# A change to a kernel

A Trainium2 kernel in Tile. Each change is traced through the code before it is run; then its result is given, and at the end why.

## The inputs

From the reference program:

~~~python
D_MODEL = 1024
BATCH = 1
SEQ = 1024
DEPTH = 1
CHUNK = 64
Q_BLOCK = 128
SB_HEADS = 8
SB_HEAD_DIM = 64
SB_WIDTH = SB_HEADS * SB_HEAD_DIM
DA_HEADS = 4
DA_HEAD_DIM = 64
DA_V_DIM = 2 * DA_HEAD_DIM
DA_QK_WIDTH = DA_HEADS * 2 * DA_HEAD_DIM
DA_V_WIDTH = DA_HEADS * DA_V_DIM
D_FF = 2816
N_SUB = 3
EPS = 1e-6
NEG = -1e30
IN_SIZES = (SB_WIDTH, SB_WIDTH, SB_WIDTH, DA_QK_WIDTH, DA_QK_WIDTH, DA_V_WIDTH, D_MODEL, D_MODEL)
IN_WIDTH = sum(IN_SIZES)
IN_SPLITS = tuple(int(v) for v in np.cumsum(IN_SIZES)[:-1])
kernel_name = "hybrid_stickbreak_diffattn_macaron_block"
_drawn_inputs = setup_inputs
def setup_inputs(seed: int = 0) -> dict:
    key = jax.random.key(seed)
    ks = jax.random.split(key, 24)
    f32 = jnp.float32
    def dense(k, shape, fan_in):
        return jax.random.normal(k, shape, f32) * fan_in ** -0.5
    L, D, F = DEPTH, D_MODEL, D_FF
    return {
        "x": jax.random.normal(ks[0], (BATCH, SEQ, D), f32),
        "c": jax.random.normal(ks[1], (BATCH, D), f32),
        "w_ada": dense(ks[2], (L, D, N_SUB * 3 * D), D),
        "b_ada": 0.01 * jax.random.normal(ks[3], (L, N_SUB * 3 * D), f32),
        "norm_pre": 1.0 + 0.05 * jax.random.normal(ks[4], (L, N_SUB, D), f32),
        "norm_post": 1.0 + 0.05 * jax.random.normal(ks[5], (L, N_SUB, D), f32),
        "ffn1_w_gate": dense(ks[6], (L, D, F), D),
        "ffn1_w_up": dense(ks[7], (L, D, F), D),
        "ffn1_w_down": dense(ks[8], (L, F, D), F),
        "w_in": dense(ks[9], (L, D, IN_WIDTH), D),
        "da_lambda_q1": 0.1 * jax.random.normal(ks[10], (L, DA_HEAD_DIM), f32),
        "da_lambda_k1": 0.1 * jax.random.normal(ks[11], (L, DA_HEAD_DIM), f32),
        "da_lambda_q2": 0.1 * jax.random.normal(ks[12], (L, DA_HEAD_DIM), f32),
        "da_lambda_k2": 0.1 * jax.random.normal(ks[13], (L, DA_HEAD_DIM), f32),
        "da_subln": 1.0 + 0.05 * jax.random.normal(ks[14], (L, DA_V_DIM), f32),
        "w_branch_sb": dense(ks[15], (L, SB_WIDTH, D), SB_WIDTH),
        "w_branch_da": dense(ks[16], (L, DA_V_WIDTH, D), DA_V_WIDTH),
        "w_out": dense(ks[17], (L, D, D), D),
        "ffn2_w_gate": dense(ks[18], (L, D, F), D),
        "ffn2_w_up": dense(ks[19], (L, D, F), D),
        "ffn2_w_down": dense(ks[20], (L, F, D), F),
    }
def setup_inputs(seed=0):
    import zlib
    import numpy as np
    out = dict(_drawn_inputs(seed))
    spreads = {}
    factors = {'b_ada': 3.752,
     'da_lambda_q1': 198.08,
     'da_subln': 3.326,
     'da_lambda_q2': 40.2,
     'da_lambda_k2': 8.0}
    for name, (base, spread) in spreads.items():
        noise = np.random.default_rng([zlib.crc32(name.encode()), seed]).standard_normal(out[name].shape)
        drawn = base * np.exp(spread * noise) if base else spread * noise
        out[name] = __import__('jax').numpy.asarray(drawn.astype(out[name].dtype))
    for name, factor in factors.items():
        out[name] = (out[name] * factor).astype(out[name].dtype)
    return out
~~~

## The kernel

This version passes the check below. Parts that the changes do not touch are left out, as marked.

~~~python
import math
from contextlib import ExitStack
import numpy as np
import concourse.bacc as bacc
import concourse.bass as bass
import concourse.tile as tile
from concourse import mybir
from concourse.bass_utils import run_bass_kernel_spmd
from concourse.masks import make_identity
F32 = mybir.dt.float32
F32R = mybir.dt.float32r
BF16 = mybir.dt.bfloat16
AF = mybir.ActivationFunctionType
ALU = mybir.AluOpType
PSUM = bass.MemoryType.PSUM
DRAM = bass.MemoryType.DRAM
P = 128
D = 1024
S = 1024
NK = D // P
NT = S // P
HALF = 512
DFF = 2816
NFF = DFF // P
EPS = 1e-6
NEG = -1e30
DA_HEADS = 4
HD = 64
LAMBDA_INIT = 0.8 - 0.6 * math.exp(-0.3 * 0)
NPAIR = NFF // 2
ROWS = 4
QT = 13
NFIRST = 3
STEPS = ((6, 8, 10), (0, 3, 6, 9), (1, 3, 5, 7), (2, 6, 9), (2, 5, 8), (4, 6, 8))
STG = 6
SB = 6
WIDE = 4
EXP_LN_TABLE = 6
SCALE = 1.0 / math.sqrt(HD)
def build(ctx, tc, A, out):
    nc = tc.nc
    V, ACT, PE, POOL, SP = nc.vector, nc.scalar, nc.tensor, nc.gpsimd, nc.sync
    const = ctx.enter_context(tc.tile_pool(name="const", bufs=1))
    dram = ctx.enter_context(tc.tile_pool(name="dram", bufs=1, space=DRAM))
    upool = ctx.enter_context(tc.tile_pool(name="upool", bufs=1))
    wpool = ctx.enter_context(tc.tile_pool(name="wpool", bufs=1))
    extra = {}
    mpool = ctx.enter_context(tc.tile_pool(name="mpool", bufs=1))
    ident = const.tile([P, P], F32, name="ident")
    make_identity(nc, ident)
    ones = const.tile([P, P], F32, name="ones")
    V.memset(ones, 1.0)
    colsT = const.tile([P, 128], F32, name="colsT")
    badaT, npreT, npostT = colsT[:, :72], colsT[:, 72:96], colsT[:, 96:120]
    few = const.tile([P, 24], F32, name="few")
    eps, lnb, warm = (few[:, n:n + 1] for n in range(3))
    V.memset(eps, EPS)
    V.memset(lnb, -32.0 * math.log(2.0))
    const.tile([P, 24], F32, name="spare")
    h_dram = [dram.tile([NT, P, D], F32, name=f"h_dram{i}") for i in range(2)]
    def bank_bufs(tag):
        return {"bufs": 6} if tag == "pa" else {}
    c_dram = dram.tile([1, D], F32, name="c_dram")
    def mod_sum(w, c, col, add, scale=1.0):
        return V.tensor_tensor_reduce(out=w, in0=w, in1=c, scale=scale, scalar=add, op0=ALU.mult, op1=ALU.add, accum_out=col)
    def mod_col(mp, j, c, add, scale=None, t=None):
        if t is None:
            t = const.tile([P, NK], F32, name=f"modcol{j}")
        for k in range(NK):
            w = mp.tile([P, D], F32, name="wada", tag="row", bufs=ROWS - 1)
            SP.dma_start(w, A["wada"][j * NK + k])
            mod_sum(w, c, t[:, k:k + 1], add[:, k:k + 1], 1.0 if scale is None else scale[:, k:k + 1])
            yield
        return t
    def pre_cols(i):
        return badaT[:, (3 * i + 1) * NK:(3 * i + 2) * NK], npreT[:, i * NK:(i + 1) * NK]
    def post_cols(i):
        return badaT[:, (3 * i + 2) * NK:(3 * i + 3) * NK], npostT[:, i * NK:(i + 1) * NK]
    def prepare_pre(i):
        add, scale = pre_cols(i)
        return V.scalar_tensor_tensor(add, add, 1.0, scale, ALU.add, ALU.mult)
    def prepare_cols():
        for i in range(3):
            if i > 0:
                prepare_pre(i)
            add, scale = post_cols(i)
            V.tensor_scalar_mul(scale, scale, 1.0 if i == 1 else 0.5)
            V.tensor_mul(add, add, scale)
    def silu_c(mp):
        c = mp.tile([P, D], F32, name="csil", tag="csil")
        SP.dma_start(c, c_dram.broadcast_to([P, D]))
        return c
    def mods(mp, i, c):
        b = yield from mod_col(mp, 3 * i, c, badaT[:, 3 * i * NK:(3 * i + 1) * NK])
        a = yield from mod_col(mp, 3 * i + 1, c, *pre_cols(i))
        ab[i] = a, b
    def mod_gate(mp, i, c):
        wide = mp.tile([P, 32], F32, name=f"gcol{i}", tag="gcol", bufs=1)
        V.memset(wide, 0.0)
        yield from mod_col(mp, 3 * i + 2, c, *post_cols(i), t=wide[:, :NK])
        turned = mp.tile([P, 32], F32, name=f"grow{i}", tag="growT", bufs=1)
        V.transpose(turned, wide)
        row = dram.tile([1, D], F32, name=f"g_dram{i}")
        for b in range(4):
            SP.dma_start(row.rearrange("o (k b c) -> b (o k) c", b=4, c=32)[b], turned[32 * b:32 * b + NK])
        gates[i] = row.broadcast_to([P, D])
    ab, gates = {}, {}
    after = []
    started = []
    made = []
    def split(src, pool=None, tag="ws", bufs=4, eng=V):
        raw = wpool.tile([P, D], F32, name="raw", tag="raw", bufs=2)
        SP.dma_start(raw, src)
        h = (pool or wpool).tile([P, D], F32R, name="wsH", tag=tag + "H", bufs=bufs)
        l = (pool or wpool).tile([P, D], F32R, name="wsL", tag=tag + "L", bufs=bufs)
        made[:] = ACT.copy(h, raw).ins, eng.tensor_sub(l, raw, h.bitcast(F32)).ins
        return h, l
    def rstd_of(src, parts=1):
        junk = mpool.tile([P, D + 64], BF16, name="junk", tag="junk", bufs=1)
        ss = mpool.tile([P, 2], F32, name="ss", tag="ss", bufs=4)
# ... lines 121 to 125 left out
        sq = mpool.tile([P, 1], F32, name="sq", tag="sq", bufs=4)
        ACT.activation(sq, ss[:, 0:1], AF.Sqrt, bias=eps)
        r = mpool.tile([P, 1], F32, name="rs", tag="rs", bufs=4)
        V.reciprocal(r, sq)
        return r
    def u_tile(c, k, half):
        pool = upool if half == 0 else extra["u1"]
        return pool.tile([P, HALF], F32R, name=f"u{c}{k}_{half}", tag=f"u{c}{k}_{half}")
    U, kept = {}, {}
    def pre_norm(src, eng=V):
        r = rstd_of(src)
        if eng is ACT:
            ACT.mul(src, src, r)
        else:
            eng.tensor_scalar_mul(src, src, r)
    def modulate(mp, ps, k, half, ab, mtag="u32", bufs=3, eng=V):
        a, b = ab
        u32 = mp.tile([P, HALF], F32, name="u32", tag=mtag, bufs=bufs)
        ACT.activation(u32, ps, AF.Identity, bias=b[:, k:k + 1], scale=a[:, k:k + 1])
        H, L = u_tile("H", k, half), u_tile("L", k, half)
        V.tensor_copy(H, u32)
        eng.tensor_sub(L, u32, H.bitcast(F32))
        U[k, half] = (H, L)
    def transposed(psum, hn, k, half, tag):
        ps = psum.tile([P, HALF], F32, name="tps", tag=tag, **bank_bufs(tag))
        for q in range(4):
            PE.transpose(ps[:, q * P:(q + 1) * P], hn[4 * half + q][:, k * P:(k + 1) * P], ident)
        return ps
    def transpose_half(mp, psum, hn, half, ab, ks=range(NK), tag="gu", **kw):
        for k in ks:
            modulate(mp, transposed(psum, hn, k, half, tag), k, half, ab, **kw)
            yield
    def mm3(ps, pairs):
        n = len(pairs)
        for i, ((aH, aL), (bH, bL)) in enumerate(pairs):
            PE.matmul(ps, aH, bH, start=i == 0, stop=False)
            PE.matmul(ps, aH, bL, start=False, stop=False)
            PE.matmul(ps, aL, bH, start=False, stop=i == n - 1)
    def wproj(ps, w, half):
        H, L = w
        mm3(ps, [((H[:, k * P:(k + 1) * P], L[:, k * P:(k + 1) * P]), U[k, half]) for k in range(NK)])
    def rstds(pool, srcs):
        n = len(srcs)
        ss = pool.tile([P, 4], F32, name="ss4", tag="ss4", bufs=2)
        for j, src in enumerate(srcs):
            junk = mpool.tile([P, D + 64], BF16, name="junk", tag="junk", bufs=1)
            ACT.activation(junk[:, :D], src, AF.Square, scale=1.0 / 32.0, accum_out=ss[:, j:j + 1])
            yield
        sq = pool.tile([P, 4], F32, name="sq4", tag="sq4", bufs=2)
        ACT.activation(sq[:, :n], ss[:, :n], AF.Sqrt, bias=eps)
        r = pool.tile([P, 4], F32, name="rs4", tag="rs4", bufs=2)
        V.reciprocal(r[:, :n], sq[:, :n])
        return r
    def post_norm_tile(y, g, res, dst, parts=1, tail=False):
        r = rstd_of(y, parts)
        cuts = [slice(0, HALF), slice(HALF, D)] if tail else [slice(0, D)]
        for c in cuts:
            V.scalar_tensor_tensor(y[:, c], y[:, c], r, g[:, c], ALU.mult, ALU.mult)
        for c in cuts:
            V.tensor_add(y[:, c], y[:, c], res[:, c])
            SP.dma_start(dst[:, c], y[:, c])
    def halves(pool, src, tag, bufs, w=HALF, eng=V):
        h = pool.tile([P, w], F32R, name=tag + "H", tag=tag + "H", bufs=bufs)
        l = pool.tile([P, w], F32R, name=tag + "L", tag=tag + "L", bufs=bufs)
        n = src.shape[1]
        h, l = h[:, :n], l[:, :n]
        ACT.copy(h, src)
        eng.tensor_sub(l, src, h.bitcast(F32))
        return h, l
    def take_first(hn, q):
        return V.tensor_sub(hn[q][:, :HALF], hn[4 + q][:, :HALF], hn[q][:, :HALF])
    def half1_blocks(pools, fp, psum, hn, abi, tag, taken=None):
        a, b = abi
        def operands(pool, names):
            for n in names:
                TB[n] = [[pool.tile([P, HALF], F32R, name=f"{n}{hl}", tag=f"{n}{hl}", bufs=4) for _ in range(4)] for hl in "HL"]
        operands(pools[0], ("T2", "B22", "T1"))
        if taken is not hn:
            for q in range(4):
                take_first(hn, q)
        def tile(n):
            return fp.tile([P, HALF], F32, name=n, tag="q", bufs=QT)
        def put(n, j, t):
            h, l = TB[n]
            h, l = h[j], l[j]
            ACT.copy(h, t)
            V.tensor_sub(l, t, h.bitcast(F32))
        def block(n, k, half, scale, bias, tag):
            t = tile(n)
            ACT.activation(t, transposed(psum, hn, k, half, tag), AF.Identity, bias=bias, scale=scale)
            return t
        b22, t2, early = [], [], set()
        for j in range(4):
            t1 = block("t1", j, 0, a[:, j:j + 1], 0.0, "pa")
            b22.append(block("b22", j + 4, 1, a[:, j + 4:j + 5], b[:, j + 4:j + 5], tag))
            t2.append(tile("t2"))
            V.tensor_sub(t2[j], b22[j], t1)
            put("T2", j, t2[j])
            put("T1", j, t1)
            if j in kept:
                V.tensor_sub(t2[j], kept.pop(j), t2[j])
                early.add(j)
            yield
        yield
        operands(pools[1], ("T3", "T4"))
        for j in range(4):
            put("B22", j, b22[j])
        for j in range(4):
            if j not in early:
                H21, L21 = (t.bitcast(F32) for t in U[j + 4, 0])
                V.tensor_sub(t2[j], H21, t2[j])
                V.tensor_add(t2[j], t2[j], L21)
            put("T4", j, t2[j])
        yield
        for j in range(4):
            t3 = block("t3", j, 1, a[:, j:j + 1], b[:, j:j + 1], tag)
            V.tensor_sub(t3, b22[j], t3)
            put("T3", j, t3)
        yield
    TB = {}
    def first_half(n, j):
        return U[j, 0] if n == "B11" else U[j + 4, 0]
    def product(ps, w, bs, first, blocks=range(4)):
        H, L = w
        for k in blocks:
            ks = slice(k * P, (k + 1) * P)
            bH, bL = bs(k)
            PE.matmul(ps, H[:, ks], bH, start=first and k == 0, stop=False, skip_group_check=not first)
            PE.matmul(ps, H[:, ks], bL, start=False, stop=False, skip_group_check=not first)
            PE.matmul(ps, L[:, ks], bH, start=False, stop=k == 3, skip_group_check=not first)
    class Matrix:
        def __init__(self, fp, psum, src, gate):
            self.fp, self.psum, self.src, self.gate = fp, psum, src, gate
            self.c, self.w, self.parts = {}, None, None
        def load(self, raw=None, **kw):
            wH, wL = self.raw_halves(self.src[:, 0:2], raw, **kw)
            self.w = {"A11": (wH[:, :HALF], wL[:, :HALF]), "A12": (wH[:, HALF:], wL[:, HALF:])}
        def raw_halves(self, src, raw, **kw):
            if raw is None:
                raw = wpool.tile([P, 2, HALF], F32, name="raw", tag="raw", bufs=2)
                SP.dma_start(raw, src)
            self.r1 = raw
            return halves(wpool, raw.rearrange("p a b -> p (a b)"), "ws", 4, D, **kw)
        def sums(self, late, again, tag="s"):
            r1 = self.r1
            if again:
                pool, t = (wpool, "raw") if tag == "s" else (late, "r0")
                r1 = pool.tile([P, 2, HALF], F32, name="raw", tag=t, bufs=2)
                SP.dma_start(r1, self.src[:, 0:2])
            r2 = self.r2 = self.fp.tile([P, 2, HALF], F32, name="raw2", tag="raw2", bufs=2)
            SP.dma_start(r2, self.src[:, 2:4])
            s21 = late.tile([P, 2, HALF], F32, name="s21", tag=tag, bufs=4)
            self.s34 = s34 = late.tile([P, 2, HALF], F32, name="s34", tag=tag, bufs=4)
            V.tensor_add(s21[:, 1], r2[:, 0], r2[:, 1])
            V.tensor_sub(s21[:, 0], s21[:, 1], r1[:, 0])
            H = wpool.tile([P, D], F32R, name="wsH", tag="wsH", bufs=4)
            L = wpool.tile([P, D], F32R, name="wsL", tag="wsL", bufs=4)
# ... lines 283 to 291 left out
        def sums34(self):
            H, L = halves(wpool, self.s34.rearrange("p a b -> p (a b)"), "ws", 4, D)
            self.w["S3"], self.w["S4"] = (H[:, :HALF], L[:, :HALF]), (H[:, HALF:], L[:, HALF:])
        def last(self):
            self.w["A22"] = halves(wpool, self.r2[:, 1], "ws", 4, D)
        def q(self):
            return self.fp.tile([P, HALF], F32, name="q", tag="q", bufs=QT)
        def out(self, n, src):
            if self.gate is None:
                t = src if n != "C21" else self.q()
                ACT.activation(t, src, AF.Silu)
            else:
                t = self.gate.c[n]
                self.product = V.tensor_mul(t, src, t)
            self.c[n] = t
        def start_parts(self):
            self.bank = self.psum.tile([P, HALF], F32, name="bank", tag="pa", bufs=6)
            for k in range(4):
                product(self.bank, self.w["A11"], lambda k: first_half("B11", k), True, (k,))
                if k == 3 and not self.held:
                    self.copy11()
                yield
            tag, bufs = self.second
            b = self.psum.tile([P, HALF], F32, name="bank2", tag=tag, bufs=bufs)
            for k in range(4):
                product(b, self.w["A12"], lambda k: first_half("B21", k), True, (k,))
                if k < 3:
                    yield
            if self.c11 is None:
                self.copy11()
            V.tensor_add(self.c11, b, self.c11)
            self.out("C11", self.c11)
        def copy11(self):
            self.c11 = self.q()
            return ACT.copy(self.c11, self.bank)
        second, held, c11 = ("pb", 1), False, None
        def part(self, n=1):
            if self.parts is None:
                if self.w is None:
                    self.load()
                self.parts = self.start_parts()
            for _ in range(n):
                next(self.parts, None)
        def start(self):
            self.part(8)
        def p6(self):
            product(self.bank, self.w["S2"], block_of("T2"), False)
            self.c12 = self.q()
            ACT.copy(self.c12, self.bank)
        def p5(self):
            self.b = self.psum.tile([P, HALF], F32, name="bank2", tag="pb", bufs=1)
            product(self.b, self.w["S1"], block_of("T1"), True)
            self.c22 = self.q()
            self.copied = ACT.copy(self.c22, self.b)
        def p7(self):
            product(self.bank, self.w["S3"], block_of("T3"), False)
            self.added = V.tensor_add(self.c22, self.bank, self.c22)
            self.out("C22", self.c22)
        def p3(self):
            product(self.b, self.w["S4"], block_of("B22"), False)
            V.tensor_add(self.c12, self.b, self.c12)
            self.out("C12", self.c12)
        def p4(self):
            product(self.bank, self.w["A22"], block_of("T4"), False)
            self.out("C21", self.bank)
    def block_of(n):
        H, L = TB[n]
        return lambda k: (H[k], L[k])
    def rest(late, m, between=None):
        m.sums(late, False)
        m.sums34()
        m.last()
        if between is not None:
            between()
        m.p6()
        m.p5()
        m.p7()
        m.p3()
        m.p4()
# ... lines 371 to 399 left out
    def hidden(late, c, hs, hd):
        a11, a12, a21, a22 = hs["C11"], hs["C21"], hs["C12"], hs["C22"]
        s21 = late.tile([P, 2, HALF], F32, name="s21", tag="s", bufs=4)
        s34 = late.tile([P, 2, HALF], F32, name="s34", tag="s", bufs=4)
# ... lines 404 to 407 left out
        for n, t in (("A11", a11), ("A12", a12), ("A22", a22)):
            hd[n, c] = dram.tile([P, HALF], F32, name=f"hd_{n}_{c}_{len(hd)}")
# ... lines 410 to 412 left out
    def store_queue(c):
        return POOL if c == NPAIR - 1 else SP
    def both(hd, n0, n1, c, t):
        d = dram.tile([P, 2, HALF], F32, name=f"d_{n0}_{c}")
        hd[n0, c], hd[n1, c] = d[:, 0], d[:, 1]
        store_queue(c).dma_start(d, t)
    def down_sums(fp, late, src, c, hd):
        r1 = wpool.tile([P, 2, HALF], F32, name="raw", tag="raw", bufs=2)
        SP.dma_start(r1, src[:, 0:2])
        r2 = fp.tile([P, 2, HALF], F32, name="raw2", tag="raw2", bufs=2)
        SP.dma_start(r2, src[:, 2:4])
        t21 = late.tile([P, 2, HALF], F32, name="t21", tag="s", bufs=4)
        t34 = late.tile([P, 2, HALF], F32, name="t34", tag="s", bufs=4)
# ... lines 426 to 429 left out
        both(hd, "T2", "T1", c, t21)
        both(hd, "T3", "T4", c, t34)
    def ffn(wg, wu, wd, start, pending, steps_fn, per_pair, steps2_fn, i, res_src, dst):
        hd = {}
        with tc.tile_pool(name="ffa", bufs=1, side="left", reuse_waits="tile") as fp, \
                tc.tile_pool(name="ffa_ps", bufs=1, space=PSUM, reuse_waits="tile") as psum:
            mats = {}
            def pair(c):
                g = Matrix(fp, psum, A[wg][c], None)
                mats[c] = g, Matrix(fp, psum, A[wu][c], g)
                return mats[c]
            first = [m for c in range(NFIRST) for m in pair(c)]
            start(fp, psum, first)
            with tc.tile_pool(name="fft", bufs=1, side="left", reuse_waits="tile") as tp, ExitStack() as more:
                pools = [tp]
                later = pending(pools, fp, psum, tag="y")
                for n, m in enumerate(first):
                    m.start()
                    if n:
                        next(later)
                with tc.tile_pool(name="ffs", bufs=1, side="left", reuse_waits="tile") as sp:
                    for m in first[:2]:
                        m.sums(sp, True, "s0")
                    for m in first[:2]:
                        m.sums34()
                pools.append(more.enter_context(tc.tile_pool(name="fft2", bufs=1, side="left", reuse_waits="tile")))
                next(later)
                for m in first[:2]:
                    m.p6()
                first[0].p5()
                for _ in later:
                    pass
                yp.close()
                with tc.tile_pool(name="late", bufs=1, side="right", reuse_waits="tile") as late:
                    steps = steps_fn(late)
                    def follow(n):
                        if n % 2 and n // 2 < NFIRST - 1:
                            hidden(late, n // 2, mats[n // 2][1].c, hd)
                        if n > 1:
                            if n % 2 == 0:
                                down_sums(fp, late, A[wd][n // 2 - 1], n // 2 - 1, hd)
                            for _ in range((per_pair(n // 2) + n % 2) // 2):
                                next(steps, None)
                    rest_first(late, first, follow)
                    for c in range(NFIRST, NPAIR):
                        for second, m in enumerate(pair(c)):
                            if second:
                                down_sums(fp, late, A[wd][c], c, hd)
                            m.start()
                            def between(m=m, c=c):
                                with tc.issue_after(m.summed.ins):
                                    hidden(late, c - 1, mats[c - 1][1].c, hd)
                                    if c == NFIRST + 1:
                                        down_sums(fp, late, A[wd][NFIRST - 1], NFIRST - 1, hd)
                            rest(late, m, None if second else between)
                        for _ in range(per_pair(c)):
                            next(steps, None)
                    with tc.issue_after(mats[NPAIR - 1][1].product.ins):
                        hidden(late, NPAIR - 1, mats[NPAIR - 1][1].c, hd)
                    for _ in steps:
                        pass
        open_y()
        with tc.tile_pool(name="ffb0", bufs=1, side="left", reuse_waits="tile") as np_, \
                tc.tile_pool(name="ffb", bufs=1, side="left", reuse_waits="tile") as fp, \
                tc.tile_pool(name="nrm", bufs=1, side="left", reuse_waits="tile") as nrm, \
                tc.tile_pool(name="ffb_ps", bufs=4, space=PSUM, reuse_waits="tile") as psum:
            grow = np_.tile([P, D], F32, name="grow", tag="grow")
# ... lines 497 to 501 left out
            B = {"B11": 0, "B21": 2, "B22": 3}
            loads = []
            after[:] = [loads]
            def raw(n, c, cols=slice(0, HALF)):
                t = fp.tile([P, HALF], F32, name="stg", tag="stg", bufs=STG)[:, cols]
                loads.append(SP.dma_start(t, (A[wd][c][:, B[n]] if n in B else hd[n, c])[:, cols]))
                return t
            def mm(ps, s, t, ts, first, last, check, part=(0, 1, 2)):
                (sH, sL), (tH, tL) = s, t
                for n, (a, b) in enumerate(((sH, tH), (sH, tL), (sL, tH))):
                    if n in part:
                        PE.matmul(ps, a[:, ts], b, start=first and n == 0, stop=last and n == 2, skip_group_check=not check)
# ... lines 514 to 517 left out
            def finish(t):
                res = np_.tile([P, D], F32, name="res", tag="res", bufs=res_bufs)
                SP.dma_start(res, res_src(t))
                tail = i == 2 and t >= NT - 2
                post_norm_tile(y[t], grow, res, dst(t), 2 if tail else 1, tail)
                if i + 1 in ab:
                    pre_norm(y[t])
            def finish_all(ts):
                res, late = {}, []
                def load_res(t):
                    res[t] = np_.tile([P, D], F32, name="res", tag="res", bufs=res_bufs)
                    SP.dma_start(res[t], res_src(t))
                def moved():
                    with tc.issue_after(loads[-1].ins):
                        while late:
                            late.pop(0)()
# ... lines 534 to 555 left out
            for p, (sn, tn, bk) in enumerate((("A11", "B11", "A"), ("A12", "B21", "B"), ("S2", "T2", "A"), ("S1", "T1", "B"),
                                              ("S4", "B22", "B"), ("S3", "T3", "A"), ("A22", "T4", "A"))):
                if p in (0, 1, 3):
                    banks[bk] = [psum.tile([P, HALF], F32, name="bank" + bk, tag="p" + bk) for _ in range(4)]
# ... lines 560 to 576 left out
                        def block(c, s, t, ms=range(4), **kw):
                            for m in ms:
                                mm(bank[m], s, t, slice(m * P, (m + 1) * P), fresh and c == 0, c == NPAIR - 1, fresh, **kw)
# ... lines 580 to 599 left out
                    def ordered(c, f):
                        with ExitStack() as ahead:
                            for ins in () if c == 0 else copies[:2] if c < 3 else copies:
                                ahead.enter_context(tc.issue_after(ins))
                            return f()
                    def left(c):
                        cols = slice(0, HALF) if c < WIDE else slice(0, 256)
                        s = halves(fp, raw(sn, c, cols), "sb", SB, cols.stop)
                        return s, halves(fp, raw(tn, c), "tb", NPAIR)
                    def right(c):
                        return halves(fp, raw(sn, c, slice(256, HALF)), "sb", SB, 256)
                    def unit(c, ms, s, off):
                        ordered(max(c, 1), lambda: next(due, None))
                        for m in ms:
                            mm(bank[m], s, ts[c], slice(m * P - off, (m + 1) * P - off), False, c == NPAIR - 1, False)
# ... lines 615 to 671 left out
    def open_y():
        ypool[:] = [yp.enter_context(tc.tile_pool(name="ypool", bufs=1, side="right", reuse_waits="tile"))]
    def y_tile(t):
        return ypool[0].tile([P, D], F32, name=f"y{t}", tag=f"y{t}")
    open_y()
    xt = []
    def load_x(t):
        xt.append(y_tile(t))
        SP.dma_start(xt[t], A["x"][t * P:(t + 1) * P, :])
    def start0(fp, psum, mats):
        with tc.tile_pool(name="ff0", bufs=1, side="left", reuse_waits="tile") as sp:
            start0_(sp, fp, psum, mats)
    def start0_(sp, fp, psum, mats):
        ccol = sp.tile([P, NK], F32, name="ccol", tag="ccol")
# ... lines 686 to 693 left out
        def queue(engine, f, *args, **kw):
            with tc.issue_after(queued[engine]) if engine in queued else ExitStack():
                i = f(*args, **kw)
            queued[engine] = i.ins
            return i
        def on_v(f, *args, **kw):
            return queue("V", f, *args, **kw)
        def on_a(f, *args, **kw):
            return queue("A", f, *args, **kw)
        c = sp.tile([P, D], F32, name="csil", tag="csil")
        spread = []
        for h in range(2):
            ps = psum.tile([P, HALF], F32, name="cps", tag="pa", bufs=6)
# ... lines 707 to 709 left out
        acol = const.tile([P, NK], F32, name="acol0")
        bcol = const.tile([P, NK], F32, name="bcol0")
        ab[0] = acol, bcol
        rows, raws = {}, {}
        def load_row(j):
            rows[j] = sp.tile([P, D], F32, name="w0", tag="row", bufs=10)
            SP.dma_start(rows[j], A["wada"][j])
        def load_raw(i):
            raws[i] = sp.tile([P, 2, HALF], F32, name="raw0", tag="raw0", bufs=4)
            SP.dma_start(raws[i], mats[i].src[:, 0:2])
        for k in range(5):
            if k == 4:
# ... lines 722 to 726 left out
        def shift(k):
            return on_v(mod_sum, rows[k], c, bcol[:, k:k + 1], badaT[:, k:k + 1])
        def scale(k):
            add, mul = pre_cols(0)
            return on_v(mod_sum, rows[NK + k], c, acol[:, k:k + 1], add[:, k:k + 1], mul[:, k:k + 1])
        ss = sp.tile([P, NT], F32, name="ss8", tag="ss8")
        sq = sp.tile([P, NT], F32, name="sq8", tag="sq8")
        rs = sp.tile([P, NT], F32, name="rs8", tag="rs8")
        def square(t):
            junk = mpool.tile([P, D + 64], BF16, name="junk", tag="junk", bufs=1)
            on_a(ACT.activation, junk[:, :D], xt[t], AF.Square, scale=1.0 / 32.0, accum_out=ss[:, t:t + 1])
        def root(t0, t1):
            on_a(ACT.activation, sq[:, t0:t1], ss[:, t0:t1], AF.Sqrt, bias=eps)
        def inverse(t0, t1):
            on_v(V.reciprocal, rs[:, t0:t1], sq[:, t0:t1])
        def normed(t, engine):
            if engine is ACT:
                on_a(ACT.mul, xt[t], xt[t], rs[:, t:t + 1])
            else:
                on_v(V.tensor_scalar_mul, xt[t], xt[t], rs[:, t:t + 1])
        def weights(m, raw):
            H, L = (wpool.tile([P, D], F32R, name="ws" + n, tag="ws" + n, bufs=4) for n in "HL")
            m.r1 = raw
            m.w = {n: (H[:, i * HALF:(i + 1) * HALF], L[:, i * HALF:(i + 1) * HALF]) for i, n in enumerate(("A11", "A12"))}
            flat = raw.rearrange("p a b -> p (a b)")
            on_a(ACT.copy, H, flat)
            return lambda: on_v(V.tensor_sub, L, flat, H.bitcast(F32))
        for m in mats[1:3]:
            m.second = "pa", 6
        for m in mats[:4]:
            m.held = True
        for t in range(4):
            square(t)
# ... lines 760 to 767 left out
            else:
                normed(t, ACT)
        low = weights(mats[0], raws[0])
        shift(0)
        scale(0)
        ps = transposed(psum, xt, 0, 0, "y")
        for k in range(NK):
            pool, tag, bufs = (sp, "u32", 3) if k < 4 else (fp, "q", QT)
            u32 = pool.tile([P, HALF], F32, name="u32", tag=tag, bufs=bufs)
            on_a(ACT.activation, u32, ps, AF.Identity, bias=bcol[:, k:k + 1], scale=acol[:, k:k + 1])
            if k + 1 < NK:
                ps = transposed(psum, xt, k + 1, 0, "y")
            H, L = u_tile("H", k, 0), u_tile("L", k, 0)
            on_a(ACT.copy, H, u32)
            if k in (2, 3, 4):
                square(k + 2)
            if k == 6:
                root(4, 7)
            for m in {5: mats[:2], 6: mats[2:3]}.get(k, ()):
                on_a(m.copy11)
            if k == 7:
                inverse(4, 7)
# ... lines 790 to 802 left out
            if k < 2:
                low = weights(mats[k + 1], raws[k + 1])
            U[k, 0] = H, L
            if k >= 4:
# ... lines 807 to 814 left out
            if k == 3:
                load_raw(3)
            for i, m in enumerate(mats[:3]):
                if k < 4 and i <= k:
                    m.part(k + 1 if i == k else 1)
# ... lines 820 to 822 left out
        normed(7, V)
        low = weights(mats[3], raws[3])
        for q in (1, 2, 3, 0):
            on_v(take_first, xt, q)
        low()
        mats[3].part(4)
        started.append(queued["V"])
        SP.dma_start(c_dram, c[0:1, :])
    def start_half(fp, psum, mats):
        pass
    def pending0(pools, fp, psum, tag):
        return half1_blocks(pools, fp, psum, xt, ab[0], tag, xt)
    def steps1(mp):
        with tc.issue_after(started[0]):
            prepare_cols()
        c = silu_c(mp)
        yield from mod_gate(mp, 0, c)
        yield from mods(mp, 1, c)
        yield from mod_gate(mp, 1, c)
    def steps1b(mp):
        yield from mods(mp, 2, silu_c(mp))
    def steps2(mp):
        yield from mod_gate(mp, 2, silu_c(mp))
    def no_steps(mp):
        yield
# ... lines 848 to 852 left out
def mixer(e):
# ... lines 854 to 857 left out
    tc, nc, A, wpool, dram, U = n.tc, n.nc, n.A, n.wpool, n.dram, n.U
    V, ACT, PE, POOL, SP = nc.vector, nc.scalar, nc.tensor, nc.gpsimd, nc.sync
    split, mm3, wproj, ident = n.split, n.mm3, n.wproj, n.ident
    g_d = dram.tile([2, NK, P, S], F32, name="g_d")
    y_d = dram.tile([2, 2, 2, P, 2, HALF], F32, name="y_d")
    stack0, stack = ExitStack(), ExitStack()
    n.extra["u1"] = stack0.enter_context(tc.tile_pool(name="u1", bufs=1, side="left", reuse_waits="tile"))
    with tc.tile_pool(name="mixa", bufs=1, side="left", reuse_waits="tile") as pa, \
            tc.tile_pool(name="mix_ps", bufs=2, space=PSUM, reuse_waits="tile") as psum, stack:
        lo, hi = slice(0, HD), slice(HD, P)
        class Job:
            def __init__(self, srcs):
                self.srcs = srcs
                self.order = (0, 1)
                self.w = None
                self.it = None
            def load(self):
                if self.w is None:
                    self.w = [split(s) for s in self.srcs]
            def step(self):
                if self.it is None:
                    self.load()
                    self.it = self.run()
                return next(self.it, self) is not self
            def product(self, ps, pairs):
                n = len(pairs)
                for i, ((aH, aL), (bH, bL)) in enumerate(pairs):
                    PE.matmul(ps, aH, bH, start=i == 0, stop=False)
                    yield
                    PE.matmul(ps, aH, bL, start=False, stop=False)
                    yield
                    PE.matmul(ps, aL, bH, start=False, stop=i == n - 1)
                    if i < n - 1:
                        yield
            def columns(self, half):
                ps = psum.tile([P, HALF], F32, name="pps", tag="gu")
                H, L = self.w[0]
                yield from self.product(ps, [((H[:, k * P:(k + 1) * P], L[:, k * P:(k + 1) * P]), U[k, half]) for k in range(NK)])
                return ps
            def run(self):
                for half in self.order:
                    yield from self.half(half)
                    yield
        class QJob(Job):
            def __init__(self, block, scale):
                super().__init__([A["win"][block]])
                self.scale = scale
            def half(self, half):
                if half == 0:
                    self.out = pa.tile([P, 2, S], F32R, name="q", tag="q", bufs=2)
                q = self.out
                sl = slice(half * HALF, (half + 1) * HALF)
                ps = yield from self.columns(half)
                for i, (rh, rl) in enumerate(((lo, hi), (hi, lo))):
                    ACT.mul(q[rh, i, sl], ps[rh], self.scale)
                    V.scalar_tensor_tensor(q[rl, i, sl], ps[rh], self.scale, q[rh, i, sl].bitcast(F32), ALU.mult, ALU.subtract)
        class KJob(Job):
            def __init__(self, block):
                super().__init__([A["win"][block]])
            def half(self, half):
                if half == 0:
                    self.out = (pa.tile([P, 2, S], F32R, name="kd", tag="kd", bufs=2),
                                pa.tile([P, 2, S], F32R, name="kl", tag="kl", bufs=2))
                kd, kl = self.out
                sl = slice(half * HALF, (half + 1) * HALF)
                ps = yield from self.columns(half)
                for i, (rh, rl) in enumerate(((lo, hi), (hi, lo))):
                    ACT.copy(kd[rh, i, sl], ps[rh])
                    V.tensor_sub(kl[rh, i, sl], ps[rh], kd[rh, i, sl].bitcast(F32))
                    POOL.tensor_copy(kd[rl, i, sl], kd[rh, i, sl])
                    POOL.tensor_copy(kl[rl, i, sl], kl[rh, i, sl])
        class GateJob(Job):
            def __init__(self, gi, c):
                super().__init__([A["win"][24 + gi * 8 + c]])
                self.dst = g_d[gi, c]
            def half(self, half):
                ps = yield from self.columns(half)
                gt = pa.tile([P, HALF], F32, name="gt", tag="gt", bufs=2)
                ACT.copy(gt, ps)
                SP.dma_start(self.dst[:, half * HALF:(half + 1) * HALF], gt)
        class VJob(Job):
            def __init__(self, branch, c):
                super().__init__([A["wv"][branch, c, kh] for kh in range(2)])
                self.sb = branch == 0
            def half(self, half):
                if half == 0:
                    self.out = pa.tile([P, NT, 4, 2, HD] if self.sb else [P, NT, 2, 256], F32R, name="v", tag="v")
                v = self.out
                for t in range(4 * half, 4 * half + 4):
                    ts = slice((t % 4) * P, (t % 4 + 1) * P)
                    ps = psum.tile([P, HALF], F32, name="vps", tag="z", bufs=3)[:, :256]
# ... lines 949 to 956 left out
                    H, L = (v[:, t, :, 0], v[:, t, :, 1]) if self.sb else (v[:, t, 0], v[:, t, 1])
# ... lines 958 to 967 left out
        def advance(n):
            if n > 0 and keep[0]:
                with tc.issue_after(last_pe[0].ins):
                    advance_(n)
            else:
                advance_(n)
        def advance_(n):
            for _ in range(n):
                while jobs:
                    for j in jobs[:2]:
                        j.load()
                    if jobs[0].step():
                        done[0] += 1
                        break
                    jobs.pop(0)
        def qk(q, k, i, qb, c0, c1):
            z = psum.tile([P, HALF], F32, name="z", tag="z", bufs=3)[:, :c1 - c0]
            qs = slice(qb * P, (qb + 1) * P)
            kd, kl = k
            PE.matmul(z, q[:, i, qs], kd[:, i, c0:c1], start=True, stop=False)
            last_pe[0] = PE.matmul(z, q[:, i, qs], kl[:, i, c0:c1], start=False, stop=True)
            return z
        def pieces(qb):
            L = (qb + 1) * P
            return L, [(c0, min(c0 + HALF, L)) for c0 in range(0, L, HALF)]
        hook = [None]
        def av(w0, w1, j, fill):
            def transpose(g):
                ps = psum.tile([P, 2, 256], F32, name="trp", tag="tr", bufs=2)
# ... lines 997 to 1002 left out
                tH = mp.tile([P, 2, 256], F32R, name="tH", tag="tH", bufs=3)
                tL = mp.tile([P, 2, 256], F32R, name="tL", tag="tL", bufs=3)
# ... lines 1005 to 1008 left out
            def group(low, g, t):
                for i in range(2):
                    kb = 2 * g + i
                    half = kb == 2 * j + 1
                    qs = slice(P, 256) if half else slice(0, 256)
                    mms(low, kb, t[:, i, :P] if half else t[:, i], qs, kb == 2 * j and not low, kb == 1 and low == 1)
            def hooked():
                if hook[0] is not None:
                    hook[0]()
                    hook[0] = None
# ... lines 1019 to 1034 left out
        def run_av(it, mms):
            try:
                it.send(mms)
            except StopIteration:
                pass
        def y_dst(branch, k, rows, j):
            return y_d[branch, j // 2, k // 2, rows, k % 2, (j % 2) * 256:(j % 2 + 1) * 256]
        def sb_weights(hp, par, j, q, k, fill):
            ws = []
            for qb in (2 * j, 2 * j + 1):
                L, cuts = pieces(qb)
                be = mp.tile([P, S], F32, name="be", tag="wa", bufs=4)
                f = mp.tile([P, S], F32, name="f", tag="wb", bufs=2)
# ... lines 1048 to 1063 left out
        def sb_out(hp, par, j, it, vt, fill):
            h = 2 * hp + par
            pav = psum.tile([P, HALF], F32, name="pav", tag="av", bufs=1)
            def mms(low, kb, w, qs, first, last):
                PE.matmul(pav[:, qs], vt[:, kb, h % 4].rearrange("p a d -> p (a d)"), w, start=first, stop=last)
            run_av(it, mms)
            y = mp.tile([P, 256], F32, name="ysb", tag="y32", bufs=2)
            ACT.copy(y[:HD], pav[hi, :256])
            V.tensor_add(y[:HD], pav[lo, :256], y[:HD])
            SP.dma_start(y_dst(0, hp, (lo, hi)[par], j), y[:HD])
        def da_weights(h, j, q, k, fill):
            slope = 2.0 ** (-8.0 * (h + 1) / DA_HEADS)
            ws = []
            for qb in (2 * j, 2 * j + 1):
                L, cuts = pieces(qb)
                es, rs = [], []
                for m in range(2):
                    ex = mp.tile([P, S], F32, name="ex", tag="wa" if m == 0 else "wb", bufs=4 if m == 0 else 2)
                    mx = mp.tile([P, 2], F32, name="mx", tag="mx", bufs=4)
# ... lines 1083 to 1087 left out
                    nm = mp.tile([P, 1], F32, name="nm", tag="nm", bufs=4)
# ... lines 1089 to 1091 left out
                    sm = mp.tile([P, 1], F32, name="sm", tag="sm", bufs=4)
                    ACT.activation(ex[:, :L], ex[:, :L], AF.Exp, bias=nm, scale=slope, accum_out=sm)
                    r = mp.tile([P, 1], F32, name="r", tag="r", bufs=4)
# ... lines 1095 to 1097 left out
                r2 = mp.tile([P, 1], F32, name="r2", tag="r2", bufs=4)
# ... lines 1099 to 1103 left out
        def da_out(h, j, it, vt, fill):
            pav = psum.tile([P, HALF], F32, name="pav", tag="av", bufs=1)
            o = pav[:, :256]
            def mms(low, kb, w, qs, first, last):
                cs = slice((h % 2) * P, (h % 2 + 1) * P)
                last_pe[0] = PE.matmul(o[:, qs], vt[:, kb, 0, cs], w, start=first, stop=last)
                if not low:
                    PE.matmul(o[:, qs], vt[:, kb, 1, cs], w, start=False, stop=False)
            run_av(it, mms)
            ms = mp.tile([P, 280], F32, name="ms", tag="ms", bufs=1)[:, :256]
            y = mp.tile([P, 256], F32, name="yda", tag="y32", bufs=2)
# ... lines 1115 to 1117 left out
            pn = psum.tile([P, HALF], F32, name="pn", tag="z", bufs=3)[:, :256]
            PE.matmul(pn, n.ones, ms, start=True, stop=True)
            V.tensor_scalar(ms, pn, 1.0 / P, EPS, ALU.mult, ALU.add)
            ln = mp.tile([P, 256], F32, name="ln", tag="ln", bufs=1)
# ... lines 1122 to 1129 left out
        def qk_jobs(u):
            if u < 4:
                return QJob(u, SCALE), KJob(4 + u)
            h = u - 4
            slope = 2.0 ** (-8.0 * (h + 1) / DA_HEADS)
            return QJob(12 + h, SCALE / slope), KJob(16 + h)
        cur = qk_jobs(0)
        vjob = VJob(0, 0)
        first = [cur[0], cur[1], vjob]
# ... lines 1139 to 1150 left out
        mp = stack.enter_context(tc.tile_pool(name="mixb", bufs=1, side="right", reuse_waits="tile"))
        identb = mp.tile([P, P], BF16, name="identb")
        V.tensor_copy(identb, ident)
        mask_sb = mp.tile([P, P], BF16, name="mask_sb")
        SP.dma_start(mask_sb, A["mask_sb"])
        dist = mp.tile([P, S], F32, name="dist")
        SP.dma_start(dist, A["dist"])
        subT = mp.tile([P, 16], F32, name="subT")[:, :1]
        SP.dma_start(subT, A["subT"])
        subs = mp.tile([P, 1], F32, name="subs")
        V.tensor_scalar_mul(subs, subT, 1.0 - LAMBDA_INIT)
        lam = mp.tile([P, 1], F32, name="lam")
        e2 = []
        for i in range(2):
            lq = mp.tile([P, HD], F32, name=f"lq{i}", tag="lq", bufs=2)
            SP.dma_start(lq, A[f"lq{i + 1}"].broadcast_to([P, HD]))
            lk = mp.tile([P, HD], F32, name=f"lk{i}", tag="lk", bufs=2)
            SP.dma_start(lk, A[f"lk{i + 1}"].broadcast_to([P, HD]))
            V.tensor_mul(lq, lq, lk)
            d = mp.tile([P, 1], F32, name=f"ld{i}")
            V.reduce_sum(d, lq, axis=mybir.AxisListType.X)
            ex = mp.tile([P, 1], F32, name=f"le{i}")
# ... lines 1173 to 1182 left out
        for u in range(8):
# ... lines 1184 to 1204 left out
            def fill(n):
                seen[0] += n * wt[si]
                advance(max(0, min(total, int(total * seen[0] / points)) - done[0]))
            q, k = cur[0].out, cur[1].out
            if u == 7:
                y0 = [pa.tile([P, 2, 2, HALF], F32, name="y0", tag=t, bufs=2) for t in ("q", "kd")]
# ... lines 1211 to 1254 left out
        def y_halves(src, br, kp):
            row = []
            for i in range(2):
                H, L = n.u_tile("H", br * 4 + kp * 2 + i, 1), n.u_tile("L", br * 4 + kp * 2 + i, 1)
                ACT.copy(H, src[:, i])
                V.tensor_sub(L, src[:, i], H.bitcast(F32))
                row.append((H, L))
            return row
        ys0 = [[x for kp in range(2) for x in y_halves(y0[br][:, kp], br, kp)] for br in range(2)]
    n.open_y()
    with stack0, tc.tile_pool(name="mrg", bufs=1, side="left", reuse_waits="tile") as mp, \
            tc.tile_pool(name="mrg_ps", bufs=4, space=PSUM, reuse_waits="tile") as psum:
        hn = []
        grow = mp.tile([P, D], F32, name="grow1", tag="grow")
        SP.dma_start(grow, n.gates[1])
        for half in range(2):
# ... lines 1271 to 1276 left out
            with behind:
                for br in range(2 * half):
                    row = []
                    for kp in range(2):
                        raw = mp.tile([P, 2, HALF], F32, name="yraw", tag="yraw", bufs=2)
# ... lines 1282 to 1285 left out
            for c2 in range(NK // 2):
                wb = [split(A[w][c2]) for w in ("wbs", "wbd")]
                for ci in range(2):
                    c = 2 * c2 + ci
                    parts = []
                    for br in range(2):
                        wH, wL = wb[br]
                        gt = mp.tile([P, HALF], F32, name="gt2", tag="gt2", bufs=4)
# ... lines 1294 to 1296 left out
                        ps = psum.tile([P, HALF], F32, name="bps", tag="gu")
# ... lines 1298 to 1302 left out
                    mH = mp.tile([P, HALF], F32R, name="mH", tag=f"mH{c}")
                    mL = mp.tile([P, HALF], F32R, name="mL", tag=f"mL{c}")
# ... lines 1305 to 1308 left out
            for q in range(2):
# ... lines 1310 to 1315 left out
                for t in range(4):
                    ts = slice(t * P, (t + 1) * P)
                    ps = psum.tile([P, HALF], F32, name="ops", tag="y")
# ... lines 1319 to 1322 left out
                    if q == 1:
                        tt = 4 * half + t
                        res = mp.tile([P, D], F32, name="res2", tag="res2", bufs=2)
# ... lines 1326 to 1340 left out
    def cols(w, n):
        k, m = w.shape
        return f(w.reshape(k // P, P, m // n, n).transpose(2, 1, 0, 3).reshape(m // n, P, (k // P) * n))
# ... lines 1344 to 1366 left out
def kernel(**inputs):
# ... lines 1368 to 1370 left out
    A = {}
    for name, a in arrays.items():
        A[name] = nc.dram_tensor("in_" + name, a.shape, mybir.dt.from_np(a.dtype), kind="ExternalInput").ap()
    o = nc.dram_tensor("out_0", (S, D), F32, kind="ExternalOutput").ap()
# ... lines 1375 to 1380 left out
~~~

## The check

Each version is built for the chip and then run in the instruction-level simulator with its race detector on. The run must end, and the outputs must be finite and agree with the reference within bounds. A version can fail by a data race, a semaphore race, a deadlock, NaN or inf, wrong values, a read of memory that it has not written, or a refusal by the build. The simulator fills memory that was never written with NaN and refuses most reads of bytes that still belong to an earlier tile. Tile gives a tile its slot at its first write; tiles of one tag take their slots in the order in which the code first writes them, while other ready work may be reordered; a deadlock over slots is found when the kernel is built.

## Change 1, to the kernel above

~~~diff
--- before.py
+++ after.py
@@ -235,6 +235,8 @@
                 H21, L21 = (t.bitcast(F32) for t in U[j + 4, 0])
                 V.tensor_sub(t2[j], H21, t2[j])
                 V.tensor_add(t2[j], t2[j], L21)
+            if j == 0:
+                yield
             put("T4", j, t2[j])
         yield
         for j in range(4):
@@ -319,12 +321,16 @@
                     yield
             if self.c11 is None:
                 self.copy11()
+            if self.later == "add":
+                yield
             V.tensor_add(self.c11, b, self.c11)
+            if self.later == "out":
+                yield
             self.out("C11", self.c11)
         def copy11(self):
             self.c11 = self.q()
             return ACT.copy(self.c11, self.bank)
-        second, held, c11 = ("pb", 1), False, None
+        second, held, c11, later = ("pb", 1), False, None, None
         def part(self, n=1):
             if self.parts is None:
                 if self.w is None:
@@ -444,7 +450,8 @@
                 pools = [tp]
                 later = pending(pools, fp, psum, tag="y")
                 for n, m in enumerate(first):
-                    m.start()
+                    with tc.issue_after(started[0]) if m.later else ExitStack():
+                        m.start()
                     if n:
                         next(later)
                 with tc.tile_pool(name="ffs", bufs=1, side="left", reuse_waits="tile") as sp:
@@ -457,6 +464,8 @@
                 for m in first[:2]:
                     m.p6()
                 first[0].p5()
+                with tc.issue_after(first[0].copied.ins):
+                    next(later)
                 for _ in later:
                     pass
                 yp.close()
@@ -755,6 +764,8 @@
             m.second = "pa", 6
         for m in mats[:4]:
             m.held = True
+        for m, later in zip(mats, ("add", "out", "add")):
+            m.later = later
         for t in range(4):
             square(t)
             root(t, t + 1)
@@ -825,6 +836,7 @@
         for q in (1, 2, 3, 0):
             on_v(take_first, xt, q)
         low()
+        on_a(ACT.activation, warm, eps, AF.Silu)
         mats[3].part(4)
         started.append(queued["V"])
         SP.dma_start(c_dram, c[0:1, :])
~~~

### Trace

1. Hunks in order.
- `half1_blocks`: a `yield` before `put("T4", 0, ...)`. It touches T4H/T4L and the `t2` tiles (tag "q", `bufs=QT` = 13).
- `start_parts`: optional yields before the c11 add and before `out`; new class attribute `later`.
- `ffn`, first loop: `m.start()` runs under `issue_after(started[0])` where `m.later` is set.
- `ffn`, after `first[0].p5()`: one `next(later)` under `issue_after(first[0].copied.ins)`.
- `start0_`: `later` is set for mats 0 to 2; an `AF.Silu` activation from `eps` into `warm` is added.

2. Does the optional yield lose a piece of work? `start_parts` had 4 + 3 = 7 yields, so the eighth `next` finished it. With `later` set there are 8 yields, and nine calls are needed. Mats 0 to 2 receive `part(k + 1 if i == k else 1)` for k < 4, so each has had 4 calls after k = 3. Further calls may sit in omitted lines of `start0_`. `m.start()` then makes 8 more, at least 12 in all, so the add and `out` are always reached. Matrices of the second ffn keep `later = None` and 8 calls. Nothing is lost.

3. Does the deferred add hold PSUM too long? Tag "pa" has 6 bufs. Banks of mats 0, 1, 2 and 3 take four, and the `second = "pa", 6` banks of mats 1 and 2 take two: six. Mat 0's second bank is "pb". The next "pa" tile is the `t1` transpose in the first `next(later)`, at n = 1. By then the adds of mats 0 and 1 are traced. Mat 1 is of kind "out", so its add precedes its extra yield, and its second bank is released without needing that transpose. Mat 3's "pb" waits for mat 0's add, which is traced earlier at n = 0. No cycle here.

4. Is `started[0]` defined at its use? `started.append(queued["V"])` runs at the end of `start0_`, before the ffn loop. In the second ffn `m.later` is None and the `ExitStack()` is chosen. The target is a V instruction traced earlier, so the edge points backward. Closed.

5. The new activation: `eps` was written by `V.memset(eps, EPS)`, `warm` is a distinct column of `few`, both are fp32 [P, 1] in SBUF, and ScalarE may read and write them. It sits on ACT between traced work with only backward edges. Legal.

6. Resume points of `half1_blocks`. The loop over `first` calls `next(later)` for n = 1..5. Calls 1 to 4 end at the yields of blocks j = 0..3, call 5 at the plain `yield`.
- Before: call 6 ran `operands(pools[1], ...)`, four B22 puts and all four T4 puts. Only then came p6, p6, p5.
- After: call 6 runs the operands, the B22 puts and, for j = 0, at most the sub/add on `t2[0]`, then stops. No T4 put is traced. p6 of mats 0 and 1 and p5 of mat 0 follow. Call 7, inside the `issue_after`, traces T4 puts 0 to 3. The drain then does T3.

The operands themselves hold: p6 reads T2 and p5 reads T1, both put in calls 1 to 4. T4 is read only by p4, and its puts are traced before that. No unwritten read arises.

7. The moved puts are also the last readers of `t2[0..3]`. Are there still enough "q" slots at `c22`? Tiles of tag "q" alive when `first[0].p5()` first writes `c22`:
- C11 of pairs 0, 1 and 2. In a gate matrix `t = src`, so its c11 becomes `c["C11"]`; the up matrix multiplies into that same tile and frees its own c11. `hidden` reads these later, in the `late` pool after `yp.close()`. That is 3.
- `b22[0..3]`, still read by `V.tensor_sub(t3, b22[j], t3)` after the next yield. That is 4.
- `t2[0..3]`, still to be read by `put("T4", j, t2[j])`. That is 4.
- `c12` of mats 0 and 1, from the two p6 calls, held until p3. That is 2.

These make 3 + 4 + 4 + 2 = 13, exactly `QT`. `c22` in `self.copied = ACT.copy(self.c22, self.b)` is the fourteenth. Before the change the four `t2` tiles had no pending reader traced after p5, so the count there was 10 with `c22`.

8. Could the scheduler move a T4 put ahead of the copy and free a `t2` slot? A put is `ACT.copy(h, t)` followed by `V.tensor_sub(l, t, h.bitcast(F32))`. The block `with tc.issue_after(first[0].copied.ins)` puts an edge on every ACT instruction traced in it, so all four `ACT.copy(h, t2[j])` come after `copied`. The V subtraction is a different engine and gets no such edge, but it reads `h`, which that ACT copy writes. Because the `yield` precedes the put even at j = 0, none of the four escapes. So every `t2` release needs `copied`, and `copied` needs a slot.

9. Could another of the 13 be released first?
- `b22[j]`: its last reader is the T3 subtraction, which writes `t3`. That tile is itself a "q" tile, first written after `c22` in code order, so it cannot take a slot ahead of it.
- `c12`: p3 comes after p5 and reads `self.b` from p5's bank, following the c22 copy.
- The C11 tiles: their readers in `hidden` lie after the late pool opens, after T3. `rest_first` and part of `hidden` are left out, but both follow this point in the code.
- `kept` tiles are popped and consumed in calls 1 to 4, so they are not in the count and cannot help.

The wait is closed: c22 copy → free "q" slot → T4 puts → c22 copy. The second ffn has the same count, but the first meets it.

10. Weighing. The added yields in `start_parts`, the PSUM order, the warm activation and the operand order all hold. The moved T4 puts keep four `t2` tiles alive across p5, making 14 live "q" tiles against 13 slots, and the ordering edge forbids the only relief. This does not depend on the schedule, and a deadlock over slots is found when the kernel is built. The forecast is a deadlock on `c22`.

Verdict before the run: it deadlocks (chance of passing: 4 in 100).

### Result

The version deadlocked.

~~~text
DeadlockException: Deadlock detected!
Tile raw_1063 (needed by I-1064, InstDMACopy from kernel.py::427) is waiting for a slot of tag 'raw' (without tag= or offset=, a tile's tag is its name) of pool 'wpool' (bufs=2); all of that tag's slots are held by raw_859, raw_997.
Tile q_754 (needed by I-755, InstTensorCopy from kernel.py::351) is waiting for a slot of tag 'q' (without tag= or offset=, a tile's tag is its name) of pool 'ffa' (bufs=13); all of that tag's slots are held by b22_474, b22_497, b22_535, b22_592, q_347, q_374, q_568, q_725, q_739, t2_481, t2_504, t2_542, t2_599.
Tile wsH_855 (needed by I-857, InstTensorCopy from kernel.py::192) is waiting for a slot of tag 'wsH' (without tag= or offset=, a tile's tag is its name) of pool 'wpool' (bufs=4); all of that tag's slots are held by wsH_669, wsH_677, wsH_681, wsH_808.
Tile tps_775 (needed by I-776, InstMatmult from kernel.py::152) is waiting for a slot of tag 'y' of pool 'ffa_ps' (bufs=1); all of that tag's slots are held by tps_765.
Tile bank2_840 (needed by I-841, InstMatmult from kernel.py::255) is waiting for a slot of tag 'pb' of pool 'ffa_ps' (bufs=1); all of that tag's slots are held by bank2_741.
Tile raw2_999 (needed by I-1000, InstDMACopy from kernel.py::278) is waiting for a slot of tag 'raw2' (without tag= or offset=, a tile's tag is its name) of pool 'ffa' (bufs=2); all of that tag's slots are held by raw2_663, raw2_861.
If the tiles on a line above must be live at the same time, raise bufs= for their tag or give some of them another tag.
  line 1387, in kernel: with tile.TileContext(nc) as tc:
~~~

## Trying a fix

Steps 7 to 9 found this: `q_754` is `c22` of `first[0].p5()`, and its 13 holders are the three C11 tiles, two `c12`, four `b22` and four `t2`. The yield before `put("T4", 0, ...)` ties even `t2_481` behind `copied`. One release must precede p5.

~~~diff
--- before.py
+++ after.py
@@ -236,7 +236,7 @@
                 V.tensor_sub(t2[j], H21, t2[j])
                 V.tensor_add(t2[j], t2[j], L21)
+            put("T4", j, t2[j])
             if j == 0:
                 yield
-            put("T4", j, t2[j])
         yield
         for j in range(4):
~~~

Put 0 is now traced before p6 and p5 without the edge, so `t2[0]` is released and twelve "q" tiles leave the thirteenth slot to `c22`. Puts 1 to 3 still follow `copied` and then free slots for `t3`. No tile or pool size grows. The fit is exact, with nothing spare; the same count should hold in the second ffn. Left-out lines and faults hidden behind the deadlock are the remaining risk. Chance of passing: 88 in 100.

The patched version passed the check.

The run confirms that the slots suffice once `put("T4", 0, t2[0])` is traced before p5; the patched version was not run on a chip. The patch cures the fault and adds no order. It gives up deferring that one put, while puts 1 to 3 keep the edge to `copied`. Another place is `QT`, raised by one if space allows. No run tested the other hunks alone. "The same count should hold in the second ffn" agrees with the pass, but no run isolates it.

## Why change 1 failed

The rule that decides is the one given with the check: a tile takes its slot at its first write, and tiles of one tag are first written in code order. A slot is free again only after the last use of the tile that holds it. The edge of `issue_after` closed the wait, because it kept those last uses behind the very copy that needed the slot. In the kernel before the change the T4 puts were traced before p5 with no such edge, so `c22` made 10.

On a chip. The build stops while the instructions are being ordered, so no program exists and nothing reaches a chip.

The trace in hindsight. The forecast was right. Steps 7 and 8 decided it and hold: the count against `QT`, and the edge that keeps each put behind `copied`. The result settles the doubt in step 9 about an earlier release, since the build found none.

Step 2 allowed for omitted calls in `start0_`, and step 9 for unseen parts of `rest_first` and `hidden`; neither decided the case. The failing build did not test step 9's statement about the second ffn. The patched version passed with both, so one early release is enough in each.

To carry over. When a change moves the last readers of a tag's tiles behind an instruction with `issue_after`, count the tiles of that tag alive when that instruction first writes its own tile, and check that at least one slot is free or can be freed without it. The same holds for any other dependency that puts those last readers behind the instruction.
